# A change to a kernel

A Trainium2 kernel in Tile. Each change is traced through the code before it is run; then its result is given, and at the end why.

## The inputs

From the reference program:

~~~python
D_MODEL = 1024
BATCH = 1
SEQ = 512
DEPTH = 2
EPS = 1e-6
BLOCK_Q = 128
D_FF = 2816
GLA_HEADS = 4
GLA_DK = 64
GLA_DV = 128
GLA_GATE_RANK = 16
GLA_GATE_NORMALIZER = 16.0
GLA_CHUNK = 64
FOX_HEADS = 8
FOX_DH = 64
DSA_HEADS = 16
DSA_DH = 64
DSA_LATENT = 256
IDX_HEADS = 8
IDX_DIM = 64
TOPK_MAX = 256
T5_BUCKETS = 32
T5_MAX_DIST = 128
N_EVEN = (DEPTH + 1) // 2
N_ODD = DEPTH // 2
EVEN_SIZES = (GLA_HEADS * GLA_DK, GLA_HEADS * GLA_DK, GLA_HEADS * GLA_DV, GLA_HEADS * GLA_DV, GLA_GATE_RANK,
              FOX_HEADS * FOX_DH, FOX_HEADS * FOX_DH, FOX_HEADS * FOX_DH, FOX_HEADS)
ODD_SIZES = (DSA_HEADS * DSA_DH, DSA_LATENT, IDX_HEADS * IDX_DIM, IDX_DIM, IDX_HEADS)
D_IN_EVEN = sum(EVEN_SIZES)
D_IN_ODD = sum(ODD_SIZES)
EVEN_SPLITS = tuple(int(v) for v in np.cumsum(EVEN_SIZES)[:-1])
ODD_SPLITS = tuple(int(v) for v in np.cumsum(ODD_SIZES)[:-1])
D_MIX_EVEN = GLA_HEADS * GLA_DV + FOX_HEADS * FOX_DH
D_MIX_ODD = DSA_HEADS * DSA_DH
def setup_inputs(seed: int = 0) -> dict:
    key = jax.random.key(seed)
    ks = jax.random.split(key, 17)
    f32 = jnp.float32
    def nrm(k, shape, fan_in):
        return jax.random.normal(k, shape, f32) * (fan_in ** -0.5)
    def gain(k, shape):
        return 1.0 + 0.02 * jax.random.normal(k, shape, f32)
    return {
        "x": jax.random.normal(ks[0], (BATCH, SEQ, D_MODEL), f32),
        "norm_g": gain(ks[1], (DEPTH, 3, D_MODEL)),
        "ffn_w_in": nrm(ks[2], (DEPTH, 2, D_MODEL, 2 * D_FF), D_MODEL),
        "ffn_w_out": nrm(ks[3], (DEPTH, 2, D_FF, D_MODEL), D_FF),
        "even_w_in": nrm(ks[4], (N_EVEN, D_MODEL, D_IN_EVEN), D_MODEL),
        "gla_w_gate": nrm(ks[5], (N_EVEN, GLA_GATE_RANK, GLA_HEADS * GLA_DK), GLA_GATE_RANK),
        "gla_b_gate": 0.02 * jax.random.normal(ks[6], (N_EVEN, GLA_HEADS * GLA_DK), f32),
        "gla_norm_g": gain(ks[7], (N_EVEN, GLA_DV)),
        "fox_b_f": 2.0 + 0.5 * jax.random.normal(ks[8], (N_EVEN, FOX_HEADS), f32),
        "even_w_out": nrm(ks[9], (N_EVEN, D_MIX_EVEN, D_MODEL), D_MIX_EVEN),
        "odd_w_in": nrm(ks[10], (N_ODD, D_MODEL, D_IN_ODD), D_MODEL),
        "mla_kv_norm_g": gain(ks[11], (N_ODD, DSA_LATENT)),
        "mla_w_uk": nrm(ks[12], (N_ODD, DSA_HEADS, DSA_DH, DSA_LATENT), DSA_LATENT),
        "mla_w_uv": nrm(ks[13], (N_ODD, DSA_HEADS, DSA_LATENT, DSA_DH), DSA_LATENT),
        "odd_w_out": nrm(ks[14], (N_ODD, D_MIX_ODD, D_MODEL), D_MIX_ODD),
        "t5_table": 0.5 * jax.random.normal(ks[15], (T5_BUCKETS, DSA_HEADS), f32),
        "final_norm_g": gain(ks[16], (D_MODEL,)),
    }
def setup_inputs(seed=0):
    import zlib
    import numpy as np
    out = dict(_drawn_inputs(seed))
    spreads = {}
    factors = {'gla_b_gate': 6.961, 'gla_norm_g': 3.993, 'mla_kv_norm_g': 8.0, 'final_norm_g': 2.858}
    for name, (base, spread) in spreads.items():
        noise = np.random.default_rng([zlib.crc32(name.encode()), seed]).standard_normal(out[name].shape)
        drawn = base * np.exp(spread * noise) if base else spread * noise
        out[name] = __import__('jax').numpy.asarray(drawn.astype(out[name].dtype))
    for name, factor in factors.items():
        out[name] = (out[name] * factor).astype(out[name].dtype)
    return out
~~~

## The kernel

This version passes the check below. Parts that the changes do not touch are left out, as marked.

~~~python
import math
import numpy as np
import concourse.bass as bass
import concourse.tile as tile
from concourse import mybir
F32 = mybir.dt.float32
F32R = mybir.dt.float32r
U32 = mybir.dt.uint32
AF = mybir.ActivationFunctionType
OP = mybir.AluOpType
PSUM = bass.MemoryType.PSUM
S = 512
D = 1024
KT = D // 128
D_FF = 2816
NF = D_FF // 128
NH = NF // 2
EPS = 1e-6
HG, DK, DV, CH, RANK = 4, 64, 128, 64, 16
HF, DH = 8, 64
# ... lines 21 to 26 stand in the diff
    def add(self, name, gen):
        self.q.append((name, gen))
    def step(self):
        name, gen = self.q[0]
        try:
            return next(gen)
        except StopIteration:
            self.q.pop(0)
            self.done.add(name)
            return 0.0
    def fill(self, us):
        while us > 0 and self.q:
            us -= self.step()
    def need(self, name):
        while name not in self.done:
            self.step()
class Weights:
    def __init__(self, b, raw, n, piece, pool_lo):
        self.b, self.raw, self.n, self.piece, self.pool_lo = b, raw, n, piece, pool_lo
        self.parts = {}
    def split(self, j):
        b, nc = self.b, self.b.nc
        c = j * self.piece
        if c >= self.n or j in self.parts:
            return
        m = min(self.piece, self.n - c)
        hi = b.wsp.tile([128, m], F32R, name="whi")
        lo = b.wsp.tile([128, m], F32R, name="wlo")
        x = self.raw[:, c:c + m]
        nc.scalar.activation(hi, x, AF.Copy)
        if self.pool_lo:
            nc.gpsimd.tensor_tensor(lo, x, hi.bitcast(F32), op=OP.subtract)
        else:
            nc.vector.tensor_sub(lo, x, hi.bitcast(F32))
        self.parts[j] = (hi, lo)
    def at(self, c, m):
        j, c = divmod(c, self.piece)
        self.split(j)
        self.split(j + 1)
        hi, lo = self.parts[j]
        return hi[:, c:c + m], lo[:, c:c + m]
class Builder:
    def __init__(self, tc, ins, out, stages):
        self.tc, self.nc, self.i, self.out = tc, tc.nc, ins, out
        self.stages = stages
        self.table = None
    def lnexp(self):
# ... lines 74 to 79 stand in the diff
        mm = self.nc.tensor.matmul
        mm(ps, w[0], x[0], start=first, stop=False)
        mm(ps, w[0], x[1], start=False, stop=False)
        mm(ps, w[1], x[0], start=False, stop=last)
    def load_w(self, src, n, pool_lo=False, piece=512, cuts=()):
        raw = self.wraw.tile([128, n], F32, name="wraw")
        e = [0, *cuts, n]
        for a, b in zip(e[:-1], e[1:]):
            self.nc.sync.dma_start(raw[:, a:b], src[:, a:b])
        return Weights(self, raw, n, piece, pool_lo)
    def scaled(self, i, gcol):
        x = self.X[:, i]
        self.nc.scalar.activation(self.XGH[i], x, AF.Copy, scale=gcol)
        self.nc.vector.scalar_tensor_tensor(self.XGL[i], x, gcol, self.XGH[i].bitcast(F32), op0=OP.mult, op1=OP.subtract)
    def sumsq(self, i):
        nc = self.nc
        x = self.X[:, i]
        if i == 0:
            self.ss = self.one.tile([128, S], F32, name="ss")
            nc.scalar.activation(self.ss, x, AF.Square)
        else:
            sq = self.tmp.tile([128, S], F32, name="sq")
            nc.scalar.activation(sq, x, AF.Square)
            if i < KT - 1:
                nc.gpsimd.tensor_tensor(self.ss, self.ss, sq, op=OP.add)
            self.sq = sq
    def rsqrt(self, dst, ps, n=None):
        nc = self.nc
        w = dst.shape[-1]
        y = self.tmp.tile([128, w], F32, name="rs_y", bufs=1)
        v = ps
        if n:
            v = self.tmp.tile([128, w], F32, name="rs_v", bufs=1)
            nc.vector.tensor_scalar(v, ps, 1.0 / n, EPS, op0=OP.mult, op1=OP.add)
        self.lnexp()
        nc.scalar.activation(y, v, AF.Ln)
        nc.scalar.activation(y, y, AF.Exp, scale=-0.5)
        nc.vector.tensor_mul(v, v, y)
        nc.vector.tensor_mul(v, v, y)
        nc.vector.tensor_scalar(v, v, -0.5, 1.5, op0=OP.mult, op1=OP.add)
        nc.vector.tensor_mul(dst, y, v)
    def rstd_cols(self, tag="ps"):
        nc = self.nc
        ps = self.bank(tag)
# ... lines 124 to 133 left out
    def rstd_rows(self, r, tag="ps"):
        nc = self.nc
        ps = self.bank(tag)
# ... lines 137 to 139 left out
        R = self.rp.tile([128, S], F32, name="R")
# ... lines 141 to 144 left out
    def split(self, o, x):
        self.nc.scalar.activation(o[:, 0], x, AF.Copy)
        self.nc.vector.tensor_sub(o[:, 1], x, o[:, 0].bitcast(F32))
    def ffn(self, n, after, first=None):
        nc = self.nc
        H = {}
# ... lines 151 to 180 left out
        rc = self.rstd_cols()
        p.append(up_mm(len(p)))
        R, _ = self.rstd_rows(rc)
# ... lines 184 to 193 left out
    def proj_units(self, src, parts, pool_lo=False):
        n = sum(m for m, _, _ in parts) * KT
        m = parts[0][0]
        w = self.load_w(src, n, pool_lo, 512 // m * m)
        c = 0
        for m, evac, tag in parts:
            p = self.bank(tag)
            for k in range(KT):
                self.mm3(p[:m], w.at(c, m), self.XG(k), k == 0, k == KT - 1)
                c += m
                if k == KT - 1:
                    evac(p)
                if k % 2:
                    yield 1.3
    def proj(self, src, m, tag):
        got = []
        for _ in self.proj_units(src, [(m, got.append, tag)]):
            pass
        return got[0]
    def tok_units(self, src, rc, dst):
        nc = self.nc
        for half in range(2):
            w = self.load_w(src[half], KT * 256)
            for t in range(NB):
                s = slice(t * 128, t * 128 + 128)
                p = self.bank()
                for k in range(KT):
                    x = self.XG(k)
                    self.mm3(p[:, :256], (x[0][:, s], x[1][:, s]), w.at(k * 256, 256), k == 0, k == KT - 1)
                nc.scalar.activation(dst[t][:, half * 256:half * 256 + 256], p[:, :256], AF.Copy, scale=rc[:, t:t + 1])
                yield 2.6
    def out_units(self, src, O, after):
        nc = self.nc
        W, P = {}, {}
        def part(d, ks):
            for k in ks:
                self.mm3(P[d], W[d // 2].at((d % 2 * KT + k) * 128, 128), (O[k][:, 0], O[k][:, 1]), k == 0, k == KT - 1)
        def begin(d, tag):
            if d % 2 == 0:
                W[d // 2] = self.load_w(src[d // 2], 2 * KT * 128)
            P[d] = self.bank(tag)
        def end(d):
            nc.vector.tensor_add(self.X[:, d], P[d], self.X[:, d])
            after(d)
        early = 3
        for d in range(early):
            begin(d, "ps" if d < 2 else "pt")
            for k in range(KT - 1):
                part(d, [k])
                yield 0.65
        yield "last"
        for d in range(early):
            part(d, [KT - 1])
            end(d)
        for d in range(early, KT):
            begin(d, "ps")
            part(d, range(KT))
            end(d)
    def log_sigmoid(self, dst, x, tile_):
        nc = self.nc
        u, w, l = tile_(), tile_(), tile_()
        nc.vector.scalar_tensor_tensor(u, x, -1.0, x, op0=OP.mult, op1=OP.min)
        nc.scalar.activation(u, u, AF.Exp)
        nc.vector.tensor_scalar(w, u, 1.0, None, op0=OP.add)
        nc.scalar.activation(l, w, AF.Ln)
        nc.vector.tensor_scalar(w, w, -1.0, None, op0=OP.add)
        nc.vector.tensor_sub(u, u, w)
        nc.scalar.activation(w, l, AF.Exp, scale=-1.0)
        nc.vector.tensor_mul(u, u, w)
        nc.vector.tensor_add(l, l, u)
        nc.vector.scalar_tensor_tensor(dst, x, 0.0, l, op0=OP.min, op1=OP.subtract)
    def silu(self, dst, ps, R, t):
        nc = self.nc
        nc.vector.tensor_mul(dst, ps, R)
        nc.vector.tensor_scalar(t, dst, -80.0, None, op0=OP.max)
        nc.scalar.activation(t, t, AF.Exp, scale=-1.0)
# ... lines 270 to 296 stand in the diff
            pt = self.bank("pt")
            t = P.pop(u)
# ... lines 299 to 330 stand in the diff
        sm = self.mx
        m2 = lambda name="m", bufs=None: self.mx.tile([128, S], F32, name=name, bufs=bufs)
        F_ = Filler()
        ps_small = self.proj(I["even_small"], 48, "ps")
        rc = self.rstd_cols("pt")
        raw = {}
        gq = lambda pair, j: lambda p: raw.__setitem__((pair, j), p)
# ... lines 338 to 374 stand in the diff
            G3 = G.rearrange("p (n c) -> p n c", c=CH)
            nc.vector.tensor_sub(dG.rearrange("p (n c) -> p n c", c=CH), G3, G3[:, :, CH - 1:CH].broadcast_to([128, S // CH, CH]))
            nc.scalar.activation(dG, dG, AF.Exp, scale=-1.0 / 16)
            nc.scalar.activation(G, G, AF.Exp, scale=-1.0 / 16)
            nc.vector.tensor_mul(dG, dG, raw[pair, 1])
            nc.vector.tensor_mul(qd, raw[pair, 0], E)
            nc.vector.tensor_mul(kd, raw[pair, 1], G)
            return E, qd, kd, ke, dG
        D0 = gate(0)
        f = m2("g", 4)[:HF]
        nc.vector.tensor_scalar(f, low[:HF], self.cols[:HF, 2:3], None, op0=OP.add)
        self.log_sigmoid(f, f, lambda: m2("g", 4)[:HF])
        F = m2("g", 4)[:HF]
        nc.vector.tensor_tensor_scan(F, self.ones[:HF, 0:1].to_broadcast([HF, S]), f, 0.0, op0=OP.mult, op1=OP.add)
        fd = self.dram.tile([HF, S], F32, name="fd")
        nc.gpsimd.dma_start(fd, F)
        F_.need("vg")
        sg = {}
        def go_evac(h):
            def f(p):
                sg[h] = m2("sg", 2)
                self.silu(sg[h], p, R, m2("g", 4))
            return f
# ... lines 398 to 418 stand in the diff
                F_.fill(18.0)
            p = self.bank("pt")
# ... lines 421 to 427 stand in the diff
                for t in range(NB):
                    c = slice(t * 128, t * 128 + 128)
                    nc.tensor.matmul(p[:, c], kd[rows, c], qd[rows, c], start=True, stop=True)
                nc.vector.copy_predicated(A[:, hh].rearrange("p (t c) -> p t c", c=128),
                                          self.chunkmask.bitcast(U32)[:, None, :].to_broadcast([128, NB, 128]),
                                          p.rearrange("p (t c) -> p t c", c=128))
                F_.fill(1.3)
            U = [self.bank("s") for _ in range(2)]
            for n in range(S // CH - 1):
                t, r = n // 2, slice((n % 2) * 64, (n % 2) * 64 + 64)
                for hh in range(2):
                    h = 2 * pair + hh
                    nc.tensor.matmul(U[n % 2][hh * 64:hh * 64 + 64, t * DV:t * DV + DV],
                                     ke[r, t * 128 + hh * 64:t * 128 + hh * 64 + 64], vg[t][r, h * DV:h * DV + DV],
                                     start=True, stop=True)
            for n in range(S // CH - 1):
                u = U[n % 2][:, (n // 2) * DV:(n // 2) * DV + DV]
                if n == 0:
                    nc.vector.tensor_copy(ST[:, 1], u)
                else:
                    nc.vector.scalar_tensor_tensor(ST[:, n + 1], ST[:, n], E[:, n * CH + CH - 1:n * CH + CH], u,
                                                   op0=OP.mult, op1=OP.add)
            if pair == 0:
                F_.need("gla1")
                p = self.bank("pt")
                for t in range(NB):
                    nc.tensor.transpose(p[:, t * HF:t * HF + HF], F[:, t * 128:t * 128 + 128], self.ident[:HF, :HF])
                FT = sm.tile([128, NB * HF], F32, name="FT")
                nc.scalar.activation(FT, p[:, :NB * HF], AF.Copy)
            F_.fill(2.6)
            for hh in range(2):
                h = 2 * pair + hh
                rows = slice(hh * 64, hh * 64 + 64)
                o = self.bank("s")
                for t in range(NB):
                    c = slice(t * 128, t * 128 + 128)
                    nc.tensor.matmul(o[:, c], vg[t][:, h * DV:h * DV + DV], A[:, hh, c], start=True, stop=False)
                    for n in (2 * t, 2 * t + 1):
                        if n:
                            cc = slice(n * CH, n * CH + CH)
                            nc.tensor.matmul(o[:, cc], ST[rows, n], qd[rows, cc], start=False, stop=n % 2 == 1)
                sq = self.tmp.tile([128, S], F32, name="sq")
                nc.scalar.activation(sq, o, AF.Square)
                if hh == 0:
                    F_.need(f"go{pair}") if pair else F_.fill(2.6)
                else:
                    F_.fill(2.6)
                if pair == 0 and hh == 0:
                    F_.need("go0")
                p = self.bank("pt")
                nc.tensor.matmul(p, self.ones, sq, start=True, stop=True)
                rh = m2("g", 4)
# ... lines 480 to 527 stand in the diff
        for _ in self.proj_units(I["odd_qi"][0], [(128, lambda p: raw.__setitem__(0, p), "s"),
                                                  (128, lambda p: raw.__setitem__(1, p), "s")]):
            pass
# ... lines 531 to 557 stand in the diff
        for t in range(NB):
            nc.tensor.transpose(p[:, t * HI:t * HI + HI], low[64:72, t * 128:t * 128 + 128], self.ident[64:72, 64:72])
        wT = self.mx.tile([128, NB * HI], F32, name="wT")
        nc.vector.tensor_scalar(wT, p[:, :NB * HI], HI ** -0.5, 64 ** -0.5, op0=OP.mult, op1=OP.mult)
        F_.need("qi")
        acc = {b: self.mx.tile([128, 128 * (b + 1)], F32, name=f"acc{b}") for b in range(1, NB)}
        C, V, QK, M = [], [[], []], [], [self.causal]
        def latent():
            pss = self.bank("o")
            for j in range(2):
                sq = self.tmp.tile([128, S], F32, name="sq")
                nc.scalar.activation(sq, lat[j], AF.Square)
                nc.tensor.matmul(pss, self.ones, sq, start=j == 0, stop=j == 1)
                yield 0.9
            rl = self.at.tile([128, S], F32, name="pts", bufs=4)
            self.rsqrt(rl, pss, LAT)
            for j in range(2):
                nc.vector.scalar_tensor_tensor(lat[j], lat[j], self.cols[:, 4 + j:5 + j], rl, op0=OP.mult, op1=OP.mult)
                C.append(x4(F32R))
                self.split(C[j], lat[j])
        def q_evac(pair):
            def f(p):
                QK.append(x4())
                nc.vector.scalar_tensor_tensor(QK[pair][:, 0], p, DH ** -0.5, R, op0=OP.mult, op1=OP.mult)
            return f
        def qk(pair):
            w = self.load_w(I["odd_qk"][pair], 1280, True)
            p = self.bank()
            for k in range(KT):
                self.mm3(p, w.at(k * 128, 128), self.XG(k), k == 0, k == KT - 1)
                if k == KT - 1:
                    q_evac(pair)(p)
                if k % 2:
                    yield 1.3
            p = self.bank()
            for j in range(2):
                self.mm3(p, w.at((KT + j) * 128, 128), (C[j][:, 0], C[j][:, 1]), j == 0, j == 1)
            nc.scalar.activation(QK[pair][:, 1], p, AF.Copy)
            yield 1.3
        def vals():
            for half in range(2):
                w = self.load_w(I["odd_uv"][half], 1024, True)
                for t in range(NB):
                    b = slice(t * 128, t * 128 + 128)
                    p = self.bank()
                    for j in range(2):
                        self.mm3(p, (C[j][:, 0, b], C[j][:, 1, b]), w.at(j * S, S), j == 0, j == 1)
                    v = m2("v", 8)
# ... lines 606 to 617 stand in the diff
            nc.vector.tensor_add(a[:, n - 128:], a[:, n - 128:], self.causal)
            for _ in range(16):
                m8 = self.at.tile([128, 8], F32, name="m8", bufs=4)
                nc.vector.max(m8, a)
                nc.vector.match_replace(out=a, in_to_replace=m8, in_values=a, imm_value=-3.0e38)
                yield 2 * n / 960
            nc.vector.tensor_scalar(a, a, -2.0e38, NEG, op0=OP.is_ge, op1=OP.mult)
# ... lines 625 to 638 stand in the diff
        tops = Filler()
        for b in range(1, NB):
            tops.add(b, topk(b))
            M.append(acc[b])
        while F_.q:
            c = F_.step()
# ... lines 645 to 672 stand in the diff
        nc = self.nc
        R, ps = self.rstd_rows(self.rstd_cols())
        for i in (3, 4, 0, 5, 6, 1, 7, 2):
            o = self.XF[i]
            if i < 3:
                nc.gpsimd.tensor_tensor(o, o, R, op=OP.mult)
            else:
                nc.vector.tensor_mul(o, o, ps)
            nc.sync.dma_start(self.out[:, i], o)
    def build(self):
        from contextlib import ExitStack, contextmanager
        with ExitStack() as ctx:
            nc, tc = self.nc, self.tc
            pool = lambda name, bufs, **kw: ctx.enter_context(tc.tile_pool(name=name, bufs=bufs, **kw))
# ... lines 687 to 692 left out
            self.dram = pool("dram", 1, space=bass.MemoryType.DRAM)
            one = lambda name, shape, dt=F32: self.one.tile(shape, dt, name=name)
            self.lnexp()
            self.X = one("X", [128, KT, S])
# ... lines 697 to 700 left out
            self.XGH = [one(f"xgh{i}", [128, S], F32R) for i in range(KT)]
            self.XGL = [one(f"xgl{i}", [128, S], F32R) for i in range(KT)]
            self.ident = one("ident", [128, 128])
            self.causal = one("causal", [128, 128])
            self.chunkmask = one("chunkmask", [128, 128])
            self.cols = one("cols", [128, 8])
            for t, n in ((self.chunkmask, "chunkmask"), (self.ident, "ident"), (self.causal, "causal"), (self.cols, "cols")):
                nc.gpsimd.dma_start(t, self.i[n])
            def prep(n):
                def f(i):
                    self.scaled(i, self.gn[:, n, i:i + 1])
                    self.sumsq(i)
                return f
            self.XF = {}
            def last(i):
                self.XF[i] = self.fo.tile([128, S], F32, name="fo")
# ... lines 717 to 719 left out
            def psum(**banks):
                self.banks = banks
                with tc.tile_pool(name="pp", bufs=1, space=PSUM) as self.pp:
                    yield
            @contextmanager
            def mixer():
                with tc.tile_pool(name="mo", bufs=1) as self.mo, tc.tile_pool(name="mx", bufs=1) as self.mx, \
                        tc.tile_pool(name="at", bufs=2) as self.at, psum(ps=2, s=3, pt=2, o=1):
                    yield
            st = [x for x in ("ffn0", "even", "ffn1", "ffn2", "odd", "ffn3") if x in self.stages]
            gi = {"ffn0": 0, "even": 1, "ffn1": 2, "ffn2": 3, "odd": 4, "ffn3": 5}
            first = None
            xdma = lambda i: nc.sync.dma_start(self.X[:, i], self.i["x"][:, i])
            if st[0][:3] == "ffn":
                src = self.i["ffn_in"][int(st[0][3]), 0]
                raw = self.wraw.tile([128, 2048], F32, name="wraw")
                first = Weights(self, raw, 2048, 512, False)
                piece = lambda a, b: nc.sync.dma_start(raw[:, a:b], src[:, a:b])
# ... lines 738 to 747 left out
                first.split(0)
                first.split(2)
# ... lines 750 to 752 left out
            for i in range(1 if first else 0, KT):
                self.scaled(i, self.gn[:, gi[st[0]], i:i + 1])
                if first and i == 3:
                    first.split(1)
                    first.split(3)
            for i in range(KT):
                self.sumsq(i)
            for j, x in enumerate(st):
                after = prep(gi[st[j + 1]]) if j + 1 < len(st) else last if "fin" in self.stages else lambda i: None
                if x[:3] == "ffn":
                    if x == "ffn3":
                        self.fo = pool("fo", KT)
# ... lines 765 to 775 stand in the diff
                    else:
                        self.odd(after)
            if "fin" in self.stages:
                with psum(ps=2):
                    self.final()
            else:
                for i in range(KT):
                    nc.sync.dma_start(self.out[:, i], self.X[:, i])
def layout(inp):
    a = {k: np.asarray(v) for k, v in inp.items()}
    o = {}
    o["x"] = a["x"][0].T.reshape(KT, 128, S).transpose(1, 0, 2)
# ... lines 788 to 794 left out
    qg, kg, vg, go, gk, qf, kf, vf, f = np.split(w, np.cumsum([256, 256, 512, 512, 16, 512, 512, 512]).tolist(), axis=2)
# ... lines 796 to 800 left out
    cols = lambda m: m.reshape(KT, 128, 2, 256).transpose(2, 1, 0, 3).reshape(2, 128, KT * 256)
    o["even_vg"], o["even_vf"] = cols(vg), cols(vf)
# ... lines 803 to 810 left out
    c[:, 0:2] = a["gla_b_gate"][0].reshape(2, 128).T
    c[:HF, 2] = a["fox_b_f"][0]
    c[:, 3] = a["gla_norm_g"][0]
    o["cols"] = c
    w = a["odd_w_in"][0].reshape(KT, 128, -1)
    q, ckv, qi, ki, wi = np.split(w, np.cumsum([1024, 256, 512, 64]).tolist(), axis=2)
    o["odd_small"] = stat(np.concatenate([ki, wi], axis=2))
    g = tiles(qi)
# ... lines 819 to 852 left out
~~~

## The check

Each version is built for the chip and then run in the instruction-level simulator with its race detector on. The run must end, and the outputs must be finite and agree with the reference within bounds. A version can fail by a data race, a semaphore race, a deadlock, NaN or inf, wrong values, a read of memory that it has not written, or a refusal by the build. The simulator fills memory that was never written with NaN and refuses most reads of bytes that still belong to an earlier tile. Tile gives a tile its slot at its first write; tiles of one tag take their slots in the order in which the code first writes them, while other ready work may be reordered; a deadlock over slots is found when the kernel is built.

## Change 1, to the kernel above

~~~diff
--- before.py
+++ after.py
@@ -21,6 +21,8 @@
 HS, LAT, HI = 16, 256, 8
 NB = S // 128
 NEG = -1.0e30
+LAG = 5
+BIAS_LEAD = 3
 class Filler:
     def __init__(self):
         self.q, self.done = [], set()
@@ -74,6 +76,8 @@
         if self.table != "lnexp":
             self.table = "lnexp"
             self.tc.keep_in_program_order(self.nc.scalar.preload_act_table_set("natural_log_exp_and_others"))
+    def wide(self, dt=F32):
+        return self.at.tile([128, S], dt, name="p", bufs=self.n_wide)
     def bank(self, tag="ps"):
         return self.pp.tile([128, S], F32, name=tag, bufs=self.banks[tag])
     def mm3(self, ps, w, x, first, last):
@@ -270,27 +274,60 @@
         nc.scalar.activation(t, t, AF.Ln, bias=self.ones[:, 0:1])
         nc.scalar.activation(t, t, AF.Exp, scale=-1.0)
         nc.vector.tensor_mul(dst, dst, t)
-    def attention(self, n_pairs, setup, fill, act_share):
-        nc = self.nc
-        lag = 4
+    def move(self, out, x):
+        self.nc.sync.dma_start(out.bitcast(F32), x.bitcast(F32))
+    @staticmethod
+    def halves(t):
+        return t[:, 0], t[:, 1]
+    def low_part(self, lo, x, hi, pool):
+        if pool:
+            self.nc.gpsimd.tensor_tensor(lo, x, hi.bitcast(F32), op=OP.subtract)
+        else:
+            self.nc.vector.tensor_sub(lo, x, hi.bitcast(F32))
+    def stack_q(self, q, x, pool=False):
+        dma = self.move
+        self.nc.scalar.activation(q[0], x, AF.Copy)
+        yield
+        lo = self.wide(F32R)
+        self.low_part(lo, x, q[0], pool)
+        dma(q[1][64:], q[0][64:])
+        dma(q[0][64:], lo[:64])
+        dma(q[1][:64], lo[64:])
+    def stack_k(self, hi, lo, x, pool=False):
+        dma = self.move
+        self.nc.scalar.activation(hi[0], x, AF.Copy)
+        yield
+        self.low_part(lo[0], x, hi[0], pool)
+        for d in (hi, lo):
+            dma(d[1][64:], d[0][64:])
+            dma(d[1][:64], d[0][64:])
+            dma(d[0][64:], d[0][:64])
+    def attention(self, n_pairs, setup, A, head, bias, fill, act_share, otags, ahead):
+        nc = self.nc
         units = [(pair, b, hh) for pair in range(n_pairs) for b in range(NB) for hh in range(2)]
-        A, P, T = {}, {}, {}
+        P, T, H, steps = {}, {}, {}, []
+        def add_bias(i):
+            pair, b, hh = units[i]
+            P[units[i]] = bias(H[2 * pair + hh], 2 * pair + hh, b)
         def scores(pair, b, hh):
-            if pair not in A:
-                A[pair] = setup(pair)
             a = A[pair]
-            rows = slice(hh * 64, hh * 64 + 64)
+            if "l" not in a:
+                a["l"] = self.at.tile([128, 16], F32, name="l", bufs=3)
             n = 128 * (b + 1)
             s = self.bank("s")
-            nc.tensor.matmul(s[:, :n], a["q"][rows, b * 128:b * 128 + 128], a["k"][rows, :n], start=True, stop=True)
-            t = self.at.tile([128, S], F32, name="p", bufs=lag + 2)
-            c = self.at.tile([128, 4], F32, name="c", bufs=8)
-            nc.vector.tensor_tensor_reduce(out=t[:, :n], in0=s[:, :n], in1=a["bias"](hh, b), scale=-1.0, scalar=3.0e38,
-                                           op0=OP.add, op1=OP.min, accum_out=c[:, 0:1])
-            nc.scalar.activation(t[:, :n], t[:, :n], AF.Exp, bias=c[:, 0:1], scale=-1.0, accum_out=c[:, 1:2])
-            nc.vector.reciprocal(c[:, 2:3], c[:, 1:2])
-            nc.vector.tensor_scalar(t[:, :n], t[:, :n], c[:, 2:3], None, op0=OP.mult)
-            P[pair, b, hh] = t
+            q, kh, kl = a["qk"]
+            for k in (kh, kl):
+                nc.tensor.matmul(s[:, :n], q[hh][:, b * 128:b * 128 + 128], k[hh][:, :n], start=k is kh, stop=k is kl)
+            t = P[pair, b, hh]
+            u = 2 * b + hh
+            m = a["l"][:, 8 + u:9 + u]
+            nc.vector.tensor_tensor_reduce(out=t[:, :n], in0=s[:, :n], in1=t[:, :n], scale=-1.0, scalar=3.0e38,
+                                           op0=OP.add, op1=OP.min, accum_out=m)
+        def exps(pair, b, hh):
+            l = A[pair]["l"]
+            u = 2 * b + hh
+            t = P[pair, b, hh][:, :128 * (b + 1)]
+            nc.scalar.activation(t, t, AF.Exp, bias=l[:, 8 + u:9 + u], scale=-1.0, accum_out=l[:, u:u + 1])
         def transpose(i):
             u = units[i]
             n = 128 * (u[1] + 1)
@@ -299,32 +336,82 @@
             for k in range(0, n, 128):
                 nc.tensor.transpose(pt[:, k:k + 128], t[:, k:k + 128], self.ident)
             ts = self.at.tile([128, S], F32, name="pts", bufs=4)
-            if i % 3 < act_share:
+            if i % 4 < act_share:
                 nc.scalar.activation(ts[:, :n], pt[:, :n], AF.Copy)
             else:
                 nc.vector.tensor_copy(ts[:, :n], pt[:, :n])
             T[u] = ts
-        def values(pair, b):
+        def values(i, pair, b):
             a = A[pair]
             if b == 0:
-                a["o"] = self.bank("o")
+                a["o"] = self.bank(otags[pair % 2])
             for kb in range(b + 1):
                 for hh in range(2):
                     v = a["V"][kb][:, a["vcol"] + hh * 64:a["vcol"] + hh * 64 + 64]
                     nc.tensor.matmul(a["o"][hh * 64:hh * 64 + 64, b * 128:b * 128 + 128], v,
                                      T[pair, b, hh][:, kb * 128:kb * 128 + 128], start=kb == 0, stop=kb == b)
+            if b == NB - 2:
+                l = a["l"]
+                rb = self.bank("pt")
+                for c in range(NB):
+                    for hh in range(2):
+                        nc.tensor.matmul(rb[hh * 64:hh * 64 + 64, c * 128:c * 128 + 128],
+                                         l[:, 2 * c + hh:2 * c + hh + 1].to_broadcast([128, 64]), self.ident,
+                                         start=True, stop=True)
+                a["rb"] = self.at.tile([128, S], F32, name="pts", bufs=4)
+                nc.scalar.activation(a["rb"], rb, AF.Copy)
             if b == NB - 1:
-                self.split(a["dst"](), a["o"])
+                o = []
+                def norm():
+                    nc.vector.tensor_mul(a["rb"], a["o"], a["rb"])
+                def high():
+                    o.append(a["dst"]())
+                    nc.scalar.activation(o[0][:, 0], a["rb"], AF.Copy)
+                def low():
+                    nc.vector.tensor_sub(o[0][:, 1], a["rb"], o[0][:, 0].bitcast(F32))
+                later[i + 1], later[i + 2], later[i + 3] = [norm], [high], [low]
+        def prepare(i):
+            pair = units[i][0]
+            for h in range(2 * pair, 2 * min(pair + 2, n_pairs)):
+                if h not in H and (h < 2 or i % 8 > 1):
+                    H[h] = head(h)
+            for p in range(pair, min(pair + 1 + ahead, n_pairs)):
+                if p not in A and (p == 0 or i % 8 > 0):
+                    g = setup(p)
+                    next(g)
+                    steps.append(g)
+            if steps:
+                try:
+                    next(steps[0])
+                except StopIteration:
+                    steps.pop(0)
         n = len(units)
-        for i in range(n + lag + 3):
-            if i < n:
-                scores(*units[i])
-            if 0 <= i - lag < n:
-                transpose(i - lag)
-            fill(i)
-            j = i - lag - 2
-            if 0 <= j < n and units[j][2] == 1:
-                values(*units[j][:2])
+        later = {}
+        prepare(0)
+        if True:
+            for i in range(BIAS_LEAD):
+                add_bias(i)
+            for i in range(n + LAG + 3):
+                if i < n:
+                    prepare(i)
+                    if i + BIAS_LEAD < n:
+                        add_bias(i + BIAS_LEAD)
+                    scores(*units[i])
+                if 0 <= i - LAG < n:
+                    transpose(i - LAG)
+                if i < n:
+                    exps(*units[i])
+                    if i % 8 == 7:
+                        later[i + 2] = [lambda l=A[units[i][0]]["l"]: nc.vector.reciprocal(l[:, :8], l[:, :8])]
+                for f in later.pop(i, ()):
+                    f()
+                fill(i)
+                j = i - LAG - 2
+                if 0 <= j < n and units[j][2] == 1:
+                    values(i, *units[j][:2])
+            for i in sorted(later):
+                for f in later[i]:
+                    f()
     def even(self, after):
         nc = self.nc
         I = self.i
@@ -338,37 +425,35 @@
         for _ in self.proj_units(I["even_gla"][0], [(128, gq(0, 0), "s"), (128, gq(0, 1), "s")]):
             pass
         R, _ = self.rstd_rows(rc, "pt")
-        O = [self.mo.tile([128, 2, S], F32R, name=f"O{k}") for k in range(HG)]
-        big = lambda j: self.mo.tile([128, 2, S], F32, name=f"x{j}")
-        A = big(0)
+        x4 = lambda dt=F32: self.mo.tile([128, 2, S], dt, name="x", bufs=12)
+        O = []
+        A = x4()
         nc.gpsimd.memset(A, 0.0)
         def gla_q(pair, p):
-            t = m2("q", 2)
+            t = m2("z", 3)
             nc.vector.scalar_tensor_tensor(t, p, DK ** -0.5, R, op0=OP.mult, op1=OP.mult)
             raw[pair, 0] = t
         def gla_k(pair, p):
-            t = m2("k", 2)
+            t = m2("z", 3)
             nc.vector.tensor_mul(t, p, R)
             raw[pair, 1] = t
         low = sm.tile([48, S], F32, name="low")
         nc.vector.tensor_mul(low, ps_small[:48], R[:48])
         gla_q(0, raw[0, 0])
         gla_k(0, raw[0, 1])
-        vg = [m2("v", 8) for _ in range(NB)]
-        vf = [m2("v", 8) for _ in range(NB)]
+        vg = [self.wide() for _ in range(NB)]
+        vf = [m2("v", 4) for _ in range(NB)]
         F_.add("vg", self.tok_units(I["even_vg"], rc, vg))
         F_.fill(4.0)
-        x = []
-        for pair in range(2):
+        def gate(pair):
             p = self.bank("s")
             nc.tensor.matmul(p, self.wgate[32:32 + RANK, pair * 128:pair * 128 + 128], low[32:32 + RANK], start=True, stop=True)
-            x.append(m2("gx", 2))
-            nc.scalar.activation(x[pair], p, AF.Identity, bias=self.cols[:, pair:pair + 1])
-        def gate(pair):
-            self.log_sigmoid(x[pair], x[pair], lambda: m2("g", 4))
+            x = m2("gx", 1)
+            nc.scalar.activation(x, p, AF.Identity, bias=self.cols[:, pair:pair + 1])
+            self.log_sigmoid(x, x, lambda: m2("g", 4))
             G = m2("g", 4)
-            nc.vector.tensor_tensor_scan(G, self.reset, x[pair], 0.0, op0=OP.mult, op1=OP.add)
-            X1, X2 = big(1), big(2)
+            nc.vector.tensor_tensor_scan(G, self.reset, x, 0.0, op0=OP.mult, op1=OP.add)
+            X1, X2 = x4(), x4()
             E, qd, kd, ke = X1[:, 0], X1[:, 1], X2[:, 0], X2[:, 1]
             dG = m2("g", 4)
             nc.scalar.activation(E, G, AF.Exp, scale=1.0 / 16)
@@ -398,21 +483,26 @@
         F_.add("gla1", self.proj_units(I["even_gla"][1], [(128, lambda p: gla_q(1, p), "ps"), (128, lambda p: gla_k(1, p), "ps")]))
         for c in range(2):
             F_.add(f"go{c}", self.proj_units(I["even_go"][c], [(128, go_evac(2 * c + j), "ps") for j in range(2)]))
-        F_.add("vf", self.tok_units(I["even_vf"], rc, vf))
         QK = {}
         def fox_q(pair):
             def f(p):
-                QK[pair] = [m2("q", 2), None]
-                nc.vector.scalar_tensor_tensor(QK[pair][0], p, DH ** -0.5, R, op0=OP.mult, op1=OP.mult)
+                t = m2("g", 4)
+                nc.vector.scalar_tensor_tensor(t, p, DH ** -0.5, R, op0=OP.mult, op1=OP.mult)
+                QK[pair] = [self.halves(x4(F32R)) for _ in range(3)]
+                for _ in self.stack_q(QK[pair][0], t):
+                    pass
             return f
         def fox_k(pair):
             def f(p):
-                QK[pair][1] = m2("k", 2)
-                nc.vector.tensor_mul(QK[pair][1], p, R)
+                t = m2("g", 4)
+                nc.vector.tensor_mul(t, p, R)
+                for _ in self.stack_k(QK[pair][1], QK[pair][2], t, True):
+                    pass
             return f
         def add_fox(pair):
             F_.add(f"fox{pair}", self.proj_units(I["even_fox"][pair], [(128, fox_q(pair), "ps"), (128, fox_k(pair), "ps")]))
         add_fox(0)
+        F_.add("vf", self.tok_units(I["even_vf"], rc, vf))
         for pair in range(2):
             E, qd, kd, ke, dG = D0 if pair == 0 else gate(1)
             if pair:
@@ -421,7 +511,7 @@
             for t in range(NB):
                 nc.tensor.transpose(p[:, t * 128:t * 128 + 128], dG[:, t * 128:t * 128 + 128], self.ident)
             nc.scalar.activation(ke, p, AF.Copy)
-            ST = big(3).rearrange("p a (n c) -> p (a n) c", c=DV)
+            ST = x4().rearrange("p a (n c) -> p (a n) c", c=DV)
             for hh in range(2):
                 rows = slice(hh * 64, hh * 64 + 64)
                 p = self.bank("s")
@@ -480,48 +570,47 @@
                 self.rsqrt(rh, p, DV)
                 nc.vector.tensor_mul(rh, o, rh)
                 nc.vector.scalar_tensor_tensor(rh, rh, self.cols[:, 3:4], sg[h], op0=OP.mult, op1=OP.mult)
+                O.append(x4(F32R))
                 self.split(O[h], rh)
-            if pair == 0:
-                add_fox(1)
         n_pairs = HF // 2
+        F_.need("vf")
+        add_fox(1)
         def setup(pair):
             F_.need(f"fox{pair}")
-            F_.need("vf")
             if 0 < pair < n_pairs - 1:
                 add_fox(pair + 1)
-            q, k = QK[pair]
-            Fk = []
-            for hh in range(2):
-                t = m2("Fk", 2)
-                nc.sync.dma_start(t, fd[2 * pair + hh:2 * pair + hh + 1, :].partition_broadcast(128))
-                Fk.append(t)
-            def bias(hh, b):
-                n = 128 * (b + 1)
-                t = self.at.tile([128, S], F32, name="tm", bufs=3)
-                c = FT[:, b * HF + 2 * pair + hh:b * HF + 2 * pair + hh + 1]
-                if b:
-                    nc.vector.tensor_scalar(t[:, :n - 128], Fk[hh][:, :n - 128], -1.0, c, op0=OP.mult, op1=OP.add)
-                nc.vector.scalar_tensor_tensor(t[:, n - 128:n], self.causal, c, Fk[hh][:, n - 128:n], op0=OP.add, op1=OP.subtract)
-                return t[:, :n]
             def dst():
-                O.append(self.mo.tile([128, 2, S], F32R, name=f"x{pair}"))
+                O.append(x4(F32R))
                 return O[-1]
-            return dict(q=q, k=k, V=vf, vcol=pair * 128, bias=bias, dst=dst)
+            A[pair] = dict(qk=QK[pair], V=vf, vcol=pair * 128, dst=dst)
+            yield
+        def head(h):
+            t = m2("z", 3)
+            nc.sync.dma_start(t, fd[h:h + 1, :].partition_broadcast(128))
+            return t
+        def bias(Fk, h, b):
+            n = 128 * (b + 1)
+            t = self.wide()
+            c = b * HF + h
+            nc.gpsimd.tensor_tensor(t[:, :n], FT[:, c:c + 1].to_broadcast([128, n]), Fk[:, :n], op=OP.subtract)
+            nc.gpsimd.tensor_tensor(t[:, n - 128:n], t[:, n - 128:n], self.causal, op=OP.add)
+            return t
         out = self.out_units(I["even_out"], O, after)
         def fill(i):
             if i >= 8 * n_pairs - 2:
                 next(out)
                 next(out)
             else:
-                F_.fill(1.3)
-        self.attention(n_pairs, setup, fill, 1)
+                F_.fill(1.7)
+        A = {}
+        self.attention(n_pairs, setup, A, head, bias, fill, 2, ("o", "o"), 1)
         for _ in out:
             pass
     def odd(self, after):
         nc = self.nc
         I = self.i
         m2 = lambda name, bufs=1: self.mx.tile([128, S], F32, name=name, bufs=bufs)
-        x4 = lambda dt=F32: self.mo.tile([128, 2, S], dt, name="x", bufs=10)
+        x4 = lambda dt=F32: self.mo.tile([128, 2, S], dt, name="x", bufs=12)
         ps_small = self.proj(I["odd_small"], 72, "ps")
         rc = self.rstd_cols("pt")
         raw = {}
@@ -531,27 +620,34 @@
         R, _ = self.rstd_rows(rc, "pt")
         tab = self.mx.tile([32, HS], F32, name="tab")
         nc.gpsimd.dma_start(tab, I["t5"])
-        hot = self.mx.tile([32, 640], F32, name="hot")
-        nc.gpsimd.dma_start(hot, I["t5_onehot"])
-        rv = self.mx.tile([HS, 640], F32, name="rv")
+        rvd = self.dram.tile([HS, 640], F32, name="rvd")
         for c in (0, 320):
+            hot = self.wide()[:32, :320]
+            nc.gpsimd.dma_start(hot, I["t5_onehot"][:, c:c + 320])
             p = self.bank("o")
-            nc.tensor.matmul(p[:HS, :320], tab, hot[:, c:c + 320], start=True, stop=True)
-            nc.scalar.activation(rv[:, c:c + 320], p[:HS, :320], AF.Copy)
-        rvd = self.dram.tile([HS, 640], F32, name="rvd")
-        nc.gpsimd.dma_start(rvd, rv)
-        low, ki = m2("low"), m2("ki")
+            nc.tensor.matmul(p[:HS, :320], tab, hot, start=True, stop=True)
+            rv = self.wide()[:HS, :320]
+            nc.scalar.activation(rv, p[:HS, :320], AF.Copy)
+            nc.gpsimd.dma_start(rvd[:, c:c + 320], rv)
+        low = self.at.tile([128, S], F32, name="pts", bufs=4)
         nc.vector.tensor_mul(low[:72], ps_small[:72], R[:72])
-        nc.vector.tensor_copy(ki[:64], low[:64])
-        nc.gpsimd.dma_start(ki[64:128], low[:64])
-        qi = [x4(), x4()]
+        ki = x4(F32R)
+        nc.scalar.activation(ki[:64, 0], low[:64], AF.Copy)
+        self.low_part(ki[:64, 1], low[:64], ki[:64, 0], False)
+        self.move(ki[64:], ki[:64])
+        qi = []
+        def qi_evac(p):
+            t = self.wide()
+            nc.vector.tensor_mul(t, p, R)
+            qi.append(self.halves(x4(F32R)))
+            for _ in self.stack_q(qi[-1], t):
+                pass
         for j in range(2):
-            nc.vector.tensor_mul(qi[0][:, j], raw[j], R)
+            qi_evac(raw[j])
         F_ = Filler()
         lat = []
-        lat_evac = lambda p: (lat.append(self.at.tile([128, S], F32, name="p", bufs=6)), nc.vector.tensor_mul(lat[-1], p, R))
-        qi_evac = lambda j: lambda p: nc.vector.tensor_mul(qi[1][:, j], p, R)
-        F_.add("qi", self.proj_units(I["odd_qi"][1], [(128, qi_evac(0), "ps"), (128, qi_evac(1), "ps")]))
+        lat_evac = lambda p: (lat.append(self.wide()), nc.vector.tensor_mul(lat[-1], p, R))
+        F_.add("qi", self.proj_units(I["odd_qi"][1], [(128, qi_evac, "ps"), (128, qi_evac, "ps")]))
         F_.add("ckv", self.proj_units(I["odd_ckv"], [(128, lat_evac, "ps"), (128, lat_evac, "ps")]))
         F_.fill(2.6)
         p = self.bank("pt")
@@ -606,12 +702,42 @@
                     nc.scalar.activation(v, p, AF.Copy)
                     V[half].append(v)
                     yield 1.3
+        O = []
+        def setup(pair):
+            def dst():
+                O.append(x4(F32R))
+                return O[-1]
+            if pair % 4 < 2:
+                qk = [self.halves(x4(F32R)) for _ in range(3)]
+            else:
+                qk = [(d[j], d[j + 1]) for d, j in [(self.XGH, 0), (self.XGL, 0), (self.XGH, 2)]] if pair % 2 else                     [(d[j], d[j + 1]) for d, j in [(self.XGH, 4), (self.XGL, 4), (self.XGL, 2)]]
+            A[pair] = dict(qk=qk, V=V[pair // 4], vcol=(pair % 4) * 128, dst=dst)
+            yield from self.stack_q(qk[0], QK[pair][:, 0])
+            yield
+            yield from self.stack_k(qk[1], qk[2], QK[pair][:, 1], True)
+        def head(h):
+            t = m2("T", 4)
+            nc.scalar.dma_start(t, bass.AP(tensor=rvd.tensor, offset=rvd.offset + h * 640, ap=[[1, 128], [1, S]]))
+            return t
+        def bias(T, h, b):
+            n = 128 * (b + 1)
+            t = self.wide()
+            nc.gpsimd.tensor_tensor(t[:, :n], M[b], T[:, n - 1::-1], op=OP.add)
+            return t
+        A = {}
+        def early(pair):
+            for _ in setup(pair):
+                yield 0.0
         F_.add("lat", latent())
         n_pairs = HS // 2
         for pair in range(n_pairs):
             F_.add(f"qk{pair}", qk(pair))
             if pair == 3:
                 F_.add("vals", vals())
+            if pair == 3:
+                F_.add("early0", early(0))
+            if pair == 6:
+                F_.add("early1", early(1))
         def topk(b):
             a = acc[b]
             n = 128 * (b + 1)
@@ -625,14 +751,14 @@
         for b in range(1, NB):
             n = 128 * (b + 1)
             for h in range(HI):
-                rows = slice((h % 2) * 64, (h % 2) * 64 + 64)
                 s = self.bank("s")
-                nc.tensor.matmul(s[:, :n], qi[h // 4][rows, (h // 2) % 2, b * 128:b * 128 + 128], ki[rows, :n], start=True, stop=True)
+                for j in range(2):
+                    nc.tensor.matmul(s[:, :n], qi[h // 2][h % 2][:, b * 128:b * 128 + 128], ki[:, j, :n], start=j == 0, stop=j == 1)
                 wc = wT[:, b * HI + h:b * HI + h + 1]
                 if h == 0:
                     nc.vector.tensor_scalar(acc[b], s[:, :n], 0.0, wc, op0=OP.max, op1=OP.mult)
                 else:
-                    r = self.at.tile([128, S], F32, name="tm", bufs=3)
+                    r = self.wide()
                     nc.scalar.activation(r[:, :n], s[:, :n], AF.Relu)
                     nc.vector.scalar_tensor_tensor(acc[b], r[:, :n], wc, acc[b], op0=OP.mult, op1=OP.add)
                 F_.fill(0.6)
@@ -645,28 +771,12 @@
             tops.fill(c)
         while tops.q:
             tops.step()
-        O = []
-        def setup(pair):
-            T = []
-            for hh in range(2):
-                t = m2("T", 2)
-                nc.sync.dma_start(t, bass.AP(tensor=rvd.tensor, offset=rvd.offset + (2 * pair + hh) * 640, ap=[[1, 128], [1, S]]))
-                T.append(t)
-            def bias(hh, b):
-                n = 128 * (b + 1)
-                t = self.at.tile([128, S], F32, name="tm", bufs=3)
-                nc.gpsimd.tensor_tensor(t[:, :n], M[b], T[hh][:, n - 1::-1], op=OP.add)
-                return t[:, :n]
-            def dst():
-                O.append(x4(F32R))
-                return O[-1]
-            return dict(q=QK[pair][:, 0], k=QK[pair][:, 1], V=V[pair // 4], vcol=(pair % 4) * 128, bias=bias, dst=dst)
         out = self.out_units(I["odd_out"], O, after)
         def fill(i):
             if i >= 8 * n_pairs - 2:
                 next(out)
                 next(out)
-        self.attention(n_pairs, setup, fill, 2)
+        self.attention(n_pairs, setup, A, head, bias, fill, 2, ("ps", "o"), 2)
         for _ in out:
             pass
     def final(self):
@@ -765,11 +875,12 @@
                     with tc.tile_pool(name="hp", bufs=13) as self.hp, tc.tile_pool(name="ft", bufs=2) as self.ft, psum(ps=8):
                         self.ffn(int(x[3]), after, first if j == 0 else None)
                     continue
+                self.n_wide = 9 if x == "even" else 10
                 with mixer():
                     if x == "even":
                         self.wgate = self.mx.tile([48, HG * DK], F32, name="wgate")
                         nc.gpsimd.dma_start(self.wgate[32:48], self.i["wgate"])
-                        self.reset = self.mx.tile([128, S], F32, name="Fk", bufs=2)
+                        self.reset = self.mx.tile([128, S], F32, name="z", bufs=3)
                         nc.gpsimd.memset(self.reset, 1.0)
                         nc.gpsimd.memset(self.reset.rearrange("p (n c) -> p n c", c=CH)[:, :, 0:1], 0.0)
                         self.even(after)
~~~

### Trace

1. Hunks in order.
   - LAG=5 and BIAS_LEAD=3 are added.
   - `wide` gives tag "p", with 9 slots in even and 10 in odd.
   - `stack_q`/`stack_k` build [hi;lo] and [k;k] operands in F32R through sync DMAs.
   - `attention` is rewritten: biases run ahead, `exps` comes after the transpose, normalisation moves after the values matmuls, and deferred work goes through the dict `later`.
   - Even: tag "x" has 12 slots, tag "z" has 3 (reset, gla q/k, heads), vg goes into "p", and fox q/k go into "x".
   - Odd: the T5 table is built in "p" tiles, qi/ki are split, XGH/XGL are reused for later pairs, and heads use "T" with 4 slots.
   - `n_wide` is set before the mixer, and the reset tile is named "z".

2. Stacked product. Is q·k complete? For half 0, q[0] is made of hi[:64] and lo[:64], because `dma(q[0][64:], lo[:64])` overwrites the upper rows after `dma(q[1][64:], q[0][64:])` has read them. Tile tracks that WAR. k[0] is made of khi[:64] twice, and kl[0] of klo twice. The contraction gives (qhi+qlo)·khi + (qhi+qlo)·klo. Half 1 has lo in rows 0-63 and hi in rows 64-127, against k[1], which is khi[64:] in both halves. `dma(d[1][:64], d[0][64:])` reads before `dma(d[0][64:], d[0][:64])` writes. The product is right.

3. Tag "p" in even: is 9 enough? At trip i, `add_bias(i + 3)` makes units i-5..i+3 live, which is 9, and `transpose(i - 5)` frees one. A `lo` from `stack_q` may make a later bias wait, but it depends only on its own copy, subtract and moves. No cycle forms.

4. Tag "z": reset, raw00 and raw01 fill 3 slots. raw10/raw11 come after gate(0) has read raw00/raw01, and reset keeps its slot until the gate(1) scan. At i=2, H[2] and H[3] are requested while H[0] and H[1] live. H[3] waits for the bias of unit 6 (i=3), which does not need H[3]; units 8 and up need H[2]/H[3] first at i=5. This resolves by reordering.

5. Tag "x" in even: before attention the live tiles are O0-O3, QK0 and QK1, 10 in all. `F_.fill(1.7)` takes two 1.3 steps a trip, so fox2's q comes at i=2 and its k at i=4. Its last tile is a 13th and waits for scores of units 6/7. The biases of those units are issued at i=3 and i=4, before that fill, so the wait can end.

6. PSUM: in even the tag "o" bank is taken by the next pair at `b == 0`, j=9, so i=16. The previous pair's `norm`, which reads `a["o"]`, is to run at i=15. That is in time.

7. Deferred work: does every closure in `later` run? It has two writers, and both assign rather than append.
   - `exps` part: `if i % 8 == 7: later[i + 2] = [lambda ... reciprocal]`.
   - `values` part: `later[i + 1], later[i + 2], later[i + 3] = [norm], [high], [low]` when `b == NB - 1`.

   First trips: i=7 sets later[9] for pair 0's reciprocal. It is popped at i=9, before the rb matmuls of `b == NB - 2` (j=5, i=12). That order is right.

   Pair 0's last values call has j=7. With `j = i - LAG - 2` = i-7, this is i=14. It sets later[15]=[norm], later[16]=[high], later[17]=[low].

   At i=15, `exps(*units[15])` runs and 15 % 8 == 7, so `later[15 + 2]` = later[17] becomes [reciprocal of pair 1]. The list holding `low` is replaced. norm is popped at 15, high at 16, and at 17 only the reciprocal runs.

8. Is that the only call of `low`? `nc.vector.tensor_sub(o[0][:, 1], x...)` stands solely in that closure; the former `self.split(a["dst"](), a["o"])` is gone. A middle trip: pair 1's values end at i=22 and set later[25], and i=23 overwrites 25. Pair 2: i=30 sets 33, and i=31 (31 < 32, so the branch runs) overwrites 33. Last pair: i=38 sets 41, and no `exps` follows since i ≥ n, so its low survives. So in even O[4], O[5] and O[6] get only [:, 0] written. Odd loses pairs 0..6 likewise.

9. Who reads the missing half? In `out_units`, `part` passes `(O[k][:, 0], O[k][:, 1])` to `mm3`, whose second matmul `mm(ps, w[0], x[1], ...)` reads O[4][:, 1]. Fill from i=30 takes k=0,1 at 30, 2,3 at 31 and 4,5 at 32, so the read of O[4] is at i=32. O[4] comes from `x4(F32R)` at i=16, after far more than 12 tiles of the tag have been written (A, two gates, two ST, O0-O3, fox0..fox3). Its slot is a reused one, so the unwritten half still belongs to an earlier tile.

10. Remaining places. The early outputs are consistent: O[6] is appended at i=32 and read at i=33; 20 of the 21 early steps run by i=39, so "last" is not passed early. `act_share` 2 with `i % 4` is only engine choice. In odd, XGH/XGL are overwritten by setups of pairs 2 and up, from i=1 on, after F_ has been drained of all projections. The bias tensor_tensor on GpSimd reads only SBUF operands, as the Trainium skill's PSUM page requires, since GpSimd cannot touch PSUM.

11. Weighing: steps 2 to 6 leave slot waits that can resolve. The overwrite in step 7 is plain Python, so it is certain on every schedule. It leaves O[4][:, 1] unwritten before the output projection. The forecast is a refused read of bytes that still hold another tile's data, in the even mixer.

Verdict before the run: it reads memory that it has not written, or goes out of bounds (chance of passing: 3 in 100).

### Result

The version read memory that it had not written, or went out of bounds.

~~~text
RuntimeError: Attempt to read data for sbuf tensor x_4500 (id: 674) accessed memory that's potentially conflicting with
  - x_4040 (line 428, 
~~~

## Trying a fix

Step 7 found it. The refused tile `x_4500` is likely `O[4]`, whose `low` the reciprocal displaces at `later[17]`; line 428, the `x4` allocation, belongs to the conflicting `x_4040`. The message is cut there. Both writers of `later` must append, preserving trip and order.

~~~diff
--- before.py
+++ after.py
@@ -370,5 +370,6 @@
                 def low():
                     nc.vector.tensor_sub(o[0][:, 1], a["rb"], o[0][:, 0].bitcast(F32))
-                later[i + 1], later[i + 2], later[i + 3] = [norm], [high], [low]
+                for d, f in enumerate((norm, high, low), 1):
+                    later.setdefault(i + d, []).append(f)
         def prepare(i):
             pair = units[i][0]
@@ -403,5 +404,5 @@
                     exps(*units[i])
                     if i % 8 == 7:
-                        later[i + 2] = [lambda l=A[units[i][0]]["l"]: nc.vector.reciprocal(l[:, :8], l[:, :8])]
+                        later.setdefault(i + 2, []).append(lambda l=A[units[i][0]]["l"]: nc.vector.reciprocal(l[:, :8], l[:, :8]))
                 for f in later.pop(i, ()):
                     f()
~~~

At trip 17 `low` and pair 1's reciprocal now both run; the same holds at 25 and 33 and throughout odd. `O[6]` gets its low half at trip 33, before that trip's `fill` reads it. Each `rb` stays in its "pts" slot one trip longer, but values of earlier units still free the other slots. The odd mixer has not been reached before and may hide a second fault, which is the main risk. Chance of passing: 77 in 100.

The patched version passed the check.

The patch cures the fault: the pass confirms that every deferred closure now runs and that the odd mixer holds nothing more the check refuses; it was not run on a chip. It gives up nothing of the change. "Both writers of `later` must append" is too strong: `values` meets empty keys, so its edit is a precaution. "Each `rb`" is too wide: the last pair's `low` already ran before the patch, so its `rb` is held no longer.

## Why change 1 failed

The rule comes from the stated check: most reads of bytes that still belong to an earlier tile are refused, the product's read of `O[k][:, 1]` among them, so both halves of a split operand need a writer before the product. Before the change, `self.split(a["dst"](), a["o"])` wrote both halves in one call, with no deferral. By the code, a chip would be harmed: stale bytes would be multiplied by the weights and added to the output (not run).

The trace in hindsight. The forecast before the run was right, by the real cause; steps 7 to 9 decided it. Recounted, these hold: the lost entries at keys 17, 25 and 33, the surviving key 41, the odd pairs 0..6, the read at i=32, and 20 of 21 early steps.

Two statements are false. Step 5 counts QK1 among the tiles live before attention. `add_fox(1)` is called only after `F_.need("vf")`, and `F_.need("fox1")` in `setup(1)` runs its evacuations at i=1, so 7 tiles (O0-O3 and QK0) are live before the first trip and 10 after `setup(1)`; the 13th tile at i=4 stands. Step 10 says "XGH/XGL are overwritten by setups of pairs 2 and up". Only pairs 2, 3, 6 and 7 use them; `if pair % 4 < 2` gives pairs 4 and 5 `x4` tiles. Step 8 also misquotes the `tensor_sub`: its second operand is `a["rb"]`, not `x`.

That the slot waits in steps 3 to 6 can end was already settled by the failing version: a deadlock over slots is found when the kernel is built, and this version stopped only at a read in the simulator. The patched version keeps `norm`, `high` and `low` at the same trips, so its pass also bears out step 6's timing and the values past that read.

To carry over. When work is deferred into a dict keyed by trip number, list every key each writer produces over a whole period; where two writers meet and the later one assigns instead of appending, find which tile write was lost and who reads it.
